# A change to a kernel

A Trainium2 kernel in raw Bass. Each change is traced through the code before it is run; then its result is given, and at the end why.

## The inputs

From the reference program:

~~~python
D_MODEL = 1024
BATCH = 1
SEQ = 512
DEPTH = 2
MLSTM_HEADS = 4
MLSTM_DH = 64
MLSTM_CHUNK = 64
CONV_K = 4
HGRN_HEADS = 4
HGRN_DK = 64
HGRN_DV = 64
HGRN_CHUNK = 32
SWA_Q_HEADS = 8
SWA_KV_HEADS = 2
SWA_DH = 64
WINDOW = 128
ROPE_THETA = 500000.0
ROT_DIM = SWA_DH // 4
D_FF = 4 * D_MODEL
PLE_DIM = 256
EPS = 1e-6
MLSTM_W = MLSTM_HEADS * MLSTM_DH
HGRN_KW = HGRN_HEADS * HGRN_DK
HGRN_VW = HGRN_HEADS * HGRN_DV
SWA_QW = SWA_Q_HEADS * SWA_DH
SWA_KVW = SWA_KV_HEADS * SWA_DH
MIX_W = MLSTM_W + HGRN_VW + SWA_QW
IN_SPLITS = (MLSTM_W, MLSTM_W, MLSTM_W, MLSTM_W, MLSTM_HEADS, MLSTM_HEADS,
             HGRN_KW, HGRN_KW, HGRN_VW, HGRN_VW, SWA_QW, SWA_KVW, SWA_KVW)
IN_W = 4 * MLSTM_W + 2 * MLSTM_HEADS + 2 * HGRN_KW + 2 * HGRN_VW + SWA_QW + 2 * SWA_KVW
N_MEM = 256
HEAD_DIM = 64
ROT_DIM_2 = HEAD_DIM // 4
NEG_INF = -1e30
N_MIXERS = 3
A_HEADS = D_MODEL // HEAD_DIM
A_WIDTH = A_HEADS * HEAD_DIM
A_PATTERNS = ((128, 1), (512, 4), (2048, 16))
A_BLOCK = 64
def setup_inputs(seed=0):
    out = dict(first_inputs(seed))
    for name, value in second_inputs(seed + 1).items():
        if name != "x":
            out[name + "_2"] = value
    return out
def setup_inputs(seed=0):
    import zlib
    import numpy as np
    out = dict(_drawn_inputs(seed))
    spreads = {}
    factors = {'mlstm_conv_b': 6.901,
     'mlstm_norm_g': 3.26,
     'hgrn_lb_logits': 8.0,
     'hgrn_norm_g': 3.203,
     'swa_q_norm_g': 8.0,
     'swa_k_norm_g': 8.0,
     'swa_sinks': 47.648,
     'ple_norm_g': 7.457,
     'ple_post_norm_g': 2.795,
     'b_lam_q1_2': 64.0,
     'b_lam_k1_2': 64.0,
     'b_lam_q2_2': 200.0,
     'b_lam_k2_2': 8.0,
     'b_sub_g_2': 15.405,
     'mix_pre_g_2': 2.777,
     'mix_post_g_2': 3.032,
     'mem_pre_g_2': 3.566,
     'mem_post_g_2': 3.25,
     'ffn_post_g_2': 3.587}
    for name, (base, spread) in spreads.items():
        noise = np.random.default_rng([zlib.crc32(name.encode()), seed]).standard_normal(out[name].shape)
        drawn = base * np.exp(spread * noise) if base else spread * noise
        out[name] = jnp.asarray(drawn.astype(out[name].dtype))
    for name, factor in factors.items():
        out[name] = (out[name] * factor).astype(out[name].dtype)
    return out
~~~

## The kernel

This version passes the check below. Parts that the changes do not touch are left out, as marked.

~~~python
from contextlib import ExitStack
import numpy as np
import concourse.bass as bass
from concourse import mybir
F32 = mybir.dt.float32
F32R = mybir.dt.float32r
I32 = mybir.dt.int32
U8 = mybir.dt.uint8
ALU = mybir.AluOpType
ACT = mybir.ActivationFunctionType
P = 128
S = 512
ST = S // P
# ... lines 14 to 21 left out
BIG = 1e30
KU = 8
RAW, SPLIT = 4, 2
H4, H8 = 256, 512
_O = dict(mq=0, mk=256, mv=512, mo=768, mi=1024, mf=1028, hq=1032, hf=1288, hi=1544, hg=1800,
          sq=2056, sk=2568, sv=2696)
def win_columns():
    r = lambda a, n: list(range(a, a + n))
    cols = r(_O["mq"], 256) + r(_O["mk"], 256) + r(_O["mo"], 256) + r(_O["hq"], 256)
    cols += r(_O["hf"], 256) + r(_O["hg"], 256) + r(_O["sq"], 512)
    cols += r(_O["sk"], 64) * 2 + r(_O["sk"] + 64, 64) * 2
    cols += r(_O["mv"], 256) + r(_O["hi"], 256) + r(_O["sv"], 128)
    cols += r(_O["mi"], 4) + [-1] * 28 + r(_O["mf"], 4) + [-1] * 92
    return cols
T_MQ, T_MK, T_MO, T_HQ, T_HF, T_HG, T_SQ, T_SK, T_MV, T_HI, T_SV, T_GATE = 0, 2, 4, 6, 8, 10, 12, 16, 18, 20, 22, 23
# ... lines 37 to 60 left out
def constants():
# ... lines 62 to 67 left out
    heads = np.zeros((12, 768), np.float32)
    heads[np.arange(768) // 64, np.arange(768)] = 1.0
# ... lines 70 to 74 left out
    band = np.where((k > q) & (k <= q + P), 0.0, -BIG).astype(np.float32)
    delta = np.arange(P)[:, None] - (np.arange(896)[None, :] - 384)
    count = (abs(delta) <= 64) * 1 + ((delta % 4 == 0) & (abs(delta) <= 256)) + ((delta % 16 == 0) & (abs(delta) <= 1024))
# ... lines 78 to 85 left out
    small = np.concatenate([np.eye(P, dtype=np.float32), rot, band, tri, halves, unit8], axis=1)
    return dict(c_small=small, c_heads=heads, c_dilated=dilated,
                c_level=np.ascontiguousarray(level.transpose(1, 0, 2)).reshape(P, 8 * P))
class Counts:
    def __init__(self, eng):
        self.eng, self.n, self.reg, self.per = eng, {}, None, {}
        self.unit = self.next = self.groups = self.squares = 0
        self.per_units = 0
    def count(self, sem, more=1):
        n = self.n[sem.name] = self.n.get(sem.name, 0) + more
        per = self.per.get(sem.name, 0) if self.reg is not None else 0
        return self.reg * per + n if per else n
    def by_unit(self, value, times=1):
        return self.reg * (self.per_units * times) + value if self.reg is not None else value
    def begun(self, value):
        return value > 0 or self.reg is not None
# ... lines 102 to 107 left out
    def pick(self, first, stride):
        return first if self.reg is None else self.reg * stride + first
class _Loop:
    def __init__(self, c, times, per, units):
        self.c, self.times, self.units = c, times, units
        self.per = {sem.name: n for sem, n in per.items()}
        self.fori = c.eng.Fori(0, times)
    def __enter__(self):
        c = self.c
        c.reg = self.fori.__enter__()
        c.per, c.per_units = self.per, self.units
    def __exit__(self, *a):
        self.fori.__exit__(*a)
        c = self.c
        c.reg = None
        for name, per in self.per.items():
            c.n[name] = c.n.get(name, 0) + (self.times - 1) * per
# ... lines 125 to 134 stand in the diff
        sem = lambda name: ctx.enter_context(nc.semaphore(name))
        top = [(nc.sbuf_base + 63) // 64 * 64]
        def place(name, shape, dt=F32, at=None):
            size = int(np.prod(shape[1:])) * (1 if dt == U8 else 4)
            if at is None:
                at, top[0] = top[0], top[0] + (size + 63) // 64 * 64
            return nc.alloc_sbuf_tensor_at(name, shape, dt, offset=at)
        def region(size):
            at, top[0] = top[0], top[0] + size
            return at
        KB = 1024
# ... lines 146 to 155 left out
        v = place("v", [P, ST, D], F32, at_v)
# ... lines 157 to 163 left out
        ident, rot, band, tri = (small[:, a:b] for a, b in ((0, 128), (128, 256), (256, 512), (512, 640)))
# ... lines 165 to 176 left out
        stat_n, stat_d, stat_s = der[:, 32:40], der[:, 40:48], der[:, 48:56]
        eps_big = der[:, 3:4]
        def in_a(name, shape, kb, dt=F32):
            return place(name, shape, dt, at_a + int(kb * KB))
        def in_b(name, shape, kb, dt=F32):
            return place(name, shape, dt, at_b + int(kb * KB))
        pos_i = in_a("pos_i", [P, S], 0, I32)
        ang = in_a("ang", [P, 3, S], 2)
        h_lp = in_a("h_lp", [P, 2, S], 0)
        h_ls = in_a("h_ls", [P, 2, S], 4)
        h_q = in_a("h_q", [P, 2, 2, S], 8)
        h_k = in_a("h_k", [P, 2, 2, S], 16)
        h_key = in_a("h_key", [P, 2, S], 24)
        h_neg = in_a("h_neg", [P, 2, S], 28)
        h_d = in_b("h_d", [P, 4, ST, P], 0)
        h_o1 = in_b("h_o1", [P, 4, 2, P], 8)
        h_o2 = in_b("h_o2", [P, 4, 2, 2 * P], 12)
        m_row = in_b("m_row", [P, 8, S], 0)
        m_end = in_b("m_end", [P, 2, S], 16)
        m_t = in_b("m_t", [P, 2, S], 20)
        m_w = in_b("m_w", [P, 2, S], 24)
        m_s = in_b("m_s", [P, 2, S], 28)
        m_col = in_a("m_col", [P, 16], 0)
        m_den = in_a("m_den", [P, 2, S], 1)
        m_rec = in_a("m_rec", [P, 2, S], 5)
        n_sq = in_a("n_sq", [P, 8, S], 0)
        n_row = in_a("n_row", [16, 2, S], 16)
# ... lines 204 to 210 stand in the diff
        SUM_BANK = 2
        loaded, x_loaded, stored = sem("loaded"), sem("x_loaded"), sem("stored")
        w_landed = [sem(f"w_landed{i}") for i in range(RAW)]
        w_hi_ready, w_lo_ready, unit_done, bank_free = sem("w_hi_ready"), sem("w_lo_ready"), sem("unit_done"), sem("bank_free")
        x_ready, a_hi_ready, a_ready = sem("x_ready"), sem("a_hi_ready"), sem("a_ready")
        h_hi_ready, h_ready = sem("h_hi_ready"), sem("h_ready")
        act_made, f_ready, y_zero = sem("act_made"), sem("f_ready"), sem("y_zero")
        sq_ready, sq_added, sum_ready, root_ready, recip_ready = (
            sem("sq_ready"), sem("sq_added"), sem("sum_ready"), sem("root_ready"), sem("recip_ready"))
        ple_landed, mem_first_landed, mem_landed, pos_landed, dil_landed = sem("ple_landed"), sem("mem_first_landed"), sem("mem_landed"), sem("pos_landed"), sem("dil_landed")
        met = {n: sem(f"met_{n}") for n in ("pe", "act", "dve", "pool")}
# ... lines 222 to 234 left out
        scores_ready, max_ready, exp_ready, norm_ready = sem("scores_ready"), sem("max_ready"), sem("exp_ready"), sem("norm_ready")
        transposed, probs_t_ready, out_ready, out_taken = sem("transposed"), sem("probs_t_ready"), sem("out_ready"), sem("out_taken")
        def col(name, layer=0, k=0):
            base, width = VCOL[name]
            return vec[:, base + layer * width + k:base + layer * width + k + 1]
        def operands(stack, layer):
            return (b_op, a_op) if stack == 1 and layer == 1 else (a_op, b_op)
        def f32(ap):
            return ap.bitcast(F32)
        def half(t, p, cols):
            return t[64 * p:64 * p + 64, cols]
        def qs(q):
            return slice(q * P, (q + 1) * P)
        def swa(layer):
            def scores(h, q, c):
# ... lines 250 to 263 stand in the diff
            return [(slice(0, S), v[:, kt, vc], prob_t[:, h % 2, kt, :], kt == 0, kt == n - 1) for kt in range(n)]
        def dilated():
# ... lines 266 to 275 stand in the diff
                return [(y[r, h, qs(q)], y[r, 8 + h, :])]
            return Attention(8, 2, 0.125, all_keys(ST), scores, None, None,
                             lambda h: [(slice(0, P), pv(h, slice(P * h, P * h + P), ST), o[:, h, :])])
        kv_y = y[:, 8:16, :].rearrange("p t (a s) -> p (t a) s", a=2)
        def cross_attention():
            def scores(h, q, c):
                return [(y[:, 2 * h + i, qs(q)], kv_y[:, 2 * h + i, :]) for i in range(2)]
            return Attention(4, 1, 0.0625, all_keys(2), scores, None, None,
                             lambda h: [(slice(0, P), pv(h, slice(P * t, P * t + P), 2), o[:, t, :])
                                        for t in (2 * h, 2 * h + 1)])
        block = ctx.enter_context(nc.Block())
        @block.sync
        def _(sp):
# ... lines 289 to 304 left out
            for n, kt in STREAM:
                if runs and runs[-1][1] == kt:
                    runs[-1][0] += n
                else:
                    runs.append([n, kt])
            for n, kt in runs:
                turns = n // RAW
                if c.unit == 0:
                    for j in range(RAW):
                        load_unit(j, kt * P)
                    turns -= 1
                if turns:
                    with c.loop(turns, {}, RAW):
                        for j in range(RAW):
                            load_unit(j, kt * P)
# ... lines 320 to 324 left out
        def _(pe):
            c = Counts(pe)
            mm = pe.matmul
            att = dict(n=0, t=0, o=0)
# ... lines 329 to 333 left out
            def unit(op, kt=8, cols=S, ready=None):
# ... lines 335 to 339 left out
                for k in range(kt):
                    if ready is not None:
                        pe.wait_ge(ready, c.count(ready))
                    ks = slice(k * P, (k + 1) * P)
                    for n, (w, t) in enumerate(((w_hi, hi), (w_hi, lo), (w_lo, hi))):
                        last = mm(bank[u % 2][:, 0:cols], w[:, u % SPLIT, ks], t[:, k, 0:cols],
                                  start=(k == 0 and n == 0), stop=(k == kt - 1 and n == 2))
                last.then_inc(unit_done, 1)
                c.unit += 1
            def sum_squares(cols=S):
                pe.wait_ge(sq_added, c.count(sq_added, 8))
                if c.groups > 0:
                    pe.wait_ge(root_ready, c.groups)
                c.groups += 1
                mm(bank[SUM_BANK][:, 0:cols], ones.broadcast_to([P, P]), sq_sum[:, 0:cols],
                   start=True, stop=True).then_inc(sum_ready, 1)
            def values(tiles):
                for t in tiles:
                    if att["t"] - 1 > 0:
                        pe.wait_ge(probs_t_ready, att["t"] - 1)
                    for tb in range(t.shape[-1] // P):
                        last = pe.transpose(bank[T_BANK[att["t"] % 2]][:, qs(tb)], t[:, qs(tb)], ident)
                    last.then_inc(transposed, 1)
                    att["t"] += 1
            def attention(a):
                def scores(g):
                    h, q = a.groups[g]
                    for comp in range(a.comps):
                        n = att["n"]
                        if n - 3 > 0:
                            pe.wait_ge(exp_ready, n - 3)
                        ops = a.scores(h, q, comp)
                        for i, (l, r) in enumerate(ops):
                            last = mm(bank[S_BANK[n % 4]][:, 0:r.shape[-1]], l, r,
                                      start=(i == 0), stop=(i == len(ops) - 1))
                        last.then_inc(scores_ready, 1)
                        att["n"] += 1
                def outputs(h, tiles):
                    if tiles > 0:
                        pe.wait_ge(probs_t_ready, tiles)
                    for rows, mms, _ in a.outputs(h):
                        if att["o"] - 1 > 0:
                            pe.wait_ge(out_taken, att["o"] - 1)
                        for cols, l, r, start, stop in mms:
# ... lines 384 to 397 stand in the diff
                    for i in range(len(a.key_tiles(q))):
# ... lines 399 to 407 stand in the diff
                    last = mm(bank[5][0:rows, :], window(j), n_sq[:, j, :], start=(j == 0), stop=(j == tiles - 1))
                last.then_inc(n_summed, 1)
                pe.wait_ge(n_recip_made, c.since(n_recip_made, 1))
                for j in range(tiles):
                    if j - 1 > 0:
                        pe.wait_ge(n_applied, c.since(n_applied, j - 1))
                    mm(bank[6 + j % 2][:, :], spread(j), n_row[0:rows, 1, :], start=True, stop=True).then_inc(n_spread, 1)
                c.add(n_squared, tiles)
                c.add(n_recip_made, 1)
                c.add(n_applied, tiles)
                meet()
            def head_norm64(tiles):
                head_norm(tiles, 2 * tiles, lambda j: halves[:, 10 - 2 * j:10 - 2 * j + 2 * tiles],
                          lambda j: heads_c[0:2 * tiles, qs(j)])
            def rope(tiles):
                for j, t in enumerate(tiles):
                    if j - 1 > 0:
                        pe.wait_ge(sin_taken, c.since(sin_taken, j - 1))
                    mm(bank[j % 2][:, :], rot, y[:, t, :], start=True, stop=True).then_inc(rotated, 1)
                c.add(sin_taken, len(tiles))
            def load(l):
                sum_squares(MEM)
                pe.wait_ge(lam_made, c.count(lam_made))
                mm(bank[3][:, 0:2], ones.broadcast_to([P, P]), lam_e, start=True, stop=True).then_inc(lam_summed, 1)
# ... lines 432 to 440 left out
            def mlstm():
                for tb in range(ST):
                    mm(bank[5][:, 4 * tb:4 * tb + 4], m_row[0:4, 3, qs(tb)], ident[0:4, 0:4], start=True, stop=True)
                for p in range(2):
                    last = mm(bank[6 + p][:, :], heads_c[0:4, qs(p)], m_row[0:4, 5, :], start=True, stop=True)
                last.then_inc(cols_made, 1)
                meet()
                blocks = [(h, j) for h in range(4) for j in range(ST)]
                def scores(n):
                    h, j = blocks[n]
                    r = slice(64 * (h % 2), 64 * (h % 2) + 64)
                    if j == 0:
                        if 4 * (h - 1) > 0:
                            pe.wait_ge(m_gap_made, c.since(m_gap_made, 4 * (h - 1)))
                        mm(bank[2 + h % 2][:, :], heads_c[0:4, 64 * h:64 * h + 1].broadcast_to([4, P]),
# ... lines 456 to 458 left out
                    mm(bank[n % 2][:, j * P:], y[r, T_MK + h // 2, qs(j)], y[r, T_MQ + h // 2, j * P:],
                       start=True, stop=True).then_inc(m_scored, 1)
                scores(0)
                for n, (h, j) in enumerate(blocks):
                    if n + 1 < len(blocks):
                        scores(n + 1)
                    pe.wait_ge(m_s_made, c.since(m_s_made, n + 1))
                    r = slice(64 * (h % 2), 64 * (h % 2) + 64)
                    w = m_s[:, n % 2, j * P:]
                    num, den = bank[6 - 2 * (h // 2)], bank[7 - 2 * (h // 2)]
                    mm(num[r, j * P:], v[:, j, 64 * h:64 * h + 64], w, start=(j == 0), stop=(j == 3))
                    mm(den[r, j * P:], ones.broadcast_to([P, 64]), w, start=(j == 0), stop=(j == 3)).then_inc(m_summed, 1)
# ... lines 471 to 473 left out
            def hgrn():
                meet()
                for lev in range(10):
                    if lev < 9:
                        pe.wait_ge(h_ops_made, c.since(h_ops_made, lev + 1))
                    for h in range(4):
                        n = 4 * lev + h
                        r = slice(64 * (h % 2), 64 * (h % 2) + 64)
# ... lines 482 to 487 left out
                        if lev == 7:
                            pairs = [(qs(0), qs(0), qs(1)), (qs(1), qs(2), qs(3))]
                        elif lev == 8:
                            late = slice(2 * P, 4 * P)
                            pairs = [(slice(0, 2 * P), qs(0), late), (late, qs(1), late)]
                        else:
                            pairs = [(qs(i), qs(i), qs(i)) for i in range(ST)]
                        for cols, ks, ls in pairs:
                            last = mm(bank[n % 4][:, cols], k_[:, ks], q_[:, ls], start=True, stop=True)
                        last.then_inc(h_scored, 1)
# ... lines 498 to 500 left out
                late = slice(2 * P, 4 * P)
                for h in range(4):
                    r = slice(64 * (h % 2), 64 * (h % 2) + 64)
                    vc = slice(256 + 64 * h, 320 + 64 * h)
                    terms = [(qs(i), i, h_d[:, h, i, :]) for i in range(ST)]
                    terms += [(qs(1), 0, h_o1[:, h, 0, :]), (qs(3), 2, h_o1[:, h, 1, :]),
                              (late, 0, h_o2[:, h, 0, :]), (late, 1, h_o2[:, h, 1, :])]
                    for i, (cols, kt, rhs) in enumerate(terms):
                        last = mm(bank[6 + h // 2][r, cols], v[:, kt, vc], rhs, start=(i == 0),
                                  stop=(i == len(terms) - 1), skip_group_check=True)
                last.then_inc(h_summed, 1)
                meet()
            def mix1(l):
                meet()
                values([y[:, t, :] for t in range(T_MV, T_SV + 1)])
# ... lines 516 to 542 left out
            def proj(l):
                h = operands(1, l)[1]
                pe.wait_ge(h_ready, c.count(h_ready, 2))
                for j in range(8):
                    unit(h, kt=2)
# ... lines 548 to 556 left out
            def mix2(l):
# ... lines 558 to 561 left out
                values([y[:, 16 + t, :] for t in range(8)])
# ... lines 563 to 565 left out
                if l == 1:
                    head_norm(8, 8, lambda j: unit8[:, 7 - j:15 - j], lambda j: ident[0:8, j:j + 1].broadcast_to([8, P]))
            def kv(l):
                h = operands(2, l)[1]
                unit(h, cols=MEM, ready=h_ready)
                for _ in range(3):
                    unit(h, cols=MEM)
                with c.loop(3, {}, 4):
                    for _ in range(4):
                        unit(h, cols=MEM)
# ... lines 576 to 581 left out
            def cross(l):
                meet()
                values([kv_y[:, 8 + t, :] for t in range(8)])
# ... lines 585 to 587 left out
            def ffn2(l):
# ... lines 589 to 591 left out
                def chunk(tiles):
# ... lines 593 to 595 left out
                    for _ in range(8):
                        unit(h, kt=tiles)
# ... lines 598 to 622 left out
        def _(act):
            c = Counts(act)
            f = act.activation
            att = dict(n=0, t=0, o=0, group=[], outs=[])
# ... lines 627 to 631 left out
            widths = [kt * P for n, kt in STREAM for _ in range(n)]
            def split_hi():
# ... lines 634 to 639 left out
                f(w_hi[:, u % SPLIT, 0:widths[u]], w_raw[:, u % RAW, 0:widths[u]], ACT.Copy).then_inc(w_hi_ready, 1)
                c.next += 1
            def step(work=None, before=None):
                split_hi()
                if before is not None:
                    before()
                if work is not None:
# ... lines 647 to 650 left out
            def square(src, cols=S):
# ... lines 652 to 654 left out
                f(sq[:, n % 2, 0:cols], src, ACT.Square).then_inc(sq_ready, 1)
                c.squares += 1
            def root_of_mean(cols=S):
                act.wait_ge(sum_ready, c.count(sum_ready))
                if c.groups > 0:
                    act.wait_ge(recip_ready, c.groups)
                c.groups += 1
                f(root[:, 0:cols], bank[SUM_BANK][:, 0:cols], ACT.Sqrt, bias=eps, scale=1.0 / D).then_inc(root_ready, 1)
            def round_x(dst, k, gain, wait=True):
                if wait:
                    act.wait_ge(x_ready, c.count(x_ready))
                f(dst[0][:, k, :], x[:, k, :], ACT.Copy, scale=gain).then_inc(a_hi_ready, 1)
                square(x[:, k, :])
            def values(n, tok=ST):
                for i in range(n):
                    act.wait_ge(transposed, c.count(transposed))
                    f(v[:, 0:tok, qs(i)], bank[T_BANK[att["t"] % 2]][:, 0:tok * P].rearrange("p (a b) -> p a b", a=tok),
                      ACT.Copy).then_inc(probs_t_ready, 1)
                    att["t"] += 1
            def attention(a):
                def exps(g):
                    h, q = a.groups[g]
                    nk = P * len(a.key_tiles(q))
                    for comp in range(a.comps):
                        n = att["n"]
                        s = n % 8
                        act.wait_ge(max_ready, c.count(max_ready))
                        if n >= 4:
                            if att["group"][n - 4] + 1 > 0:
                                act.wait_ge(transposed, att["group"][n - 4] + 1)
                        last = f(prob[:, n % 4, 0:nk], bank[S_BANK[n % 4]][:, 0:nk], ACT.Exp, bias=stat_n[:, s:s + 1],
                                 scale=a.scale, accum_out=stat_d[:, s:s + 1])
# ... lines 687 to 700 stand in the diff
                    nk = len(a.key_tiles(q))
                    f(prob_t[:, h % 2, 0:nk, qs(q)],
                      bank[T_BANK[att["t"] % 2]][:, 0:nk * P].rearrange("p (a b) -> p a b", a=nk),
                      ACT.Copy).then_inc(probs_t_ready, 1)
                    att["t"] += 1
# ... lines 706 to 711 stand in the diff
                        act.wait_ge(n_clamped, c.since(n_clamped, j + 1))
                    f(n_sq[:, j, :], src(j), ACT.Square, scale=scale).then_inc(n_squared, 1)
                c.add(n_clamped, tiles if clamped else 0)
                act.wait_ge(n_summed, c.count(n_summed))
                f(n_row[0:rows, 0, :], bank[5][0:rows, :], ACT.Sqrt, bias=(eps if bias is None else bias)[0:rows, :],
                  scale=1.0 / width).then_inc(n_root_made, 1)
                meet()
            def load(l):
                act.wait_ge(loaded, 64)
                act.wait_ge(mem_first_landed, 16)
                act.wait_ge(lam_made, c.count(lam_made))
# ... lines 723 to 726 left out
                f(lam_e, bank[3][:, 0:2], ACT.Exp).then_inc(lam_exp, 1)
                f(lb[:, 2:4], lb[:, 0:2], ACT.Sigmoid)
                f(one_lb[:, 2:4], lb[:, 0:2], ACT.Sigmoid, scale=-1.0)
                act.drain()
                f(lb[:, 0:2], lb[:, 0:2], ACT.Copy, scale=0.0).then_inc(lam_exp, 1)
# ... lines 732 to 749 left out
            def tables():
                act.wait_ge(angles_made, c.count(angles_made))
                f(sin_t[:, :], ang[:, 0, :], ACT.Sin)
                f(cos_t[:, :], ang[:, 2, :], ACT.Sin, bias=half_pi, scale=-1.0)
            def mlstm():
                act.wait_ge(cols_made, c.count(cols_made))
                f(m_col[:, :], bank[5][:, 0:16], ACT.Copy)
                for p in range(2):
                    f(m_end[:, p, :], bank[6 + p][:, :], ACT.Copy)
                meet()
                for n in range(16):
# ... lines 761 to 764 left out
                    f(m_w[:, n % 2, j * P:], m_t[:, n % 2, j * P:], ACT.Exp, scale=-1.0).then_inc(m_w_made, 1)
# ... lines 766 to 768 left out
                for p in range(2):
                    f(m_den[:, p, :], bank[7 - 2 * p][:, :], ACT.Abs).then_inc(m_den_made, 1)
                meet()
            def hgrn():
# ... lines 773 to 785 left out
                for p in range(2):
                    f(o[:, 2 + p, :], bank[6 + p][:, :], ACT.Copy)
                meet()
            def mix1(l):
# ... lines 790 to 792 left out
                values(5)
# ... lines 794 to 798 left out
                f(h_neg[:, :, :], y[:, T_HF:T_HF + 2, :], ACT.Sigmoid, scale=-1.0)
# ... lines 800 to 815 left out
            def round_o(stack, l):
                h = operands(stack, l)[1]
                for k in range(DT):
                    f(h[0][:, k, :], o[:, k, :], ACT.Copy).then_inc(h_hi_ready, 1)
# ... lines 820 to 824 left out
            def ffn1(l):
                a, h = operands(1, l)
                def chunk(first=False, last=False):
# ... lines 828 to 833 left out
                    for k in range(8):
                        step((lambda u: round_x(a, k, col("ple_g", l, k))) if last else None)
# ... lines 836 to 838 left out
                chunk(last=True)
            def proj(l):
                h = operands(1, l)[1]
                act.wait_ge(ple_landed, c.count(ple_landed, 16))
                for k in range(2):
                    f(h[0][:, k, :], ple[:, k, :], ACT.Copy).then_inc(h_hi_ready, 1)
# ... lines 845 to 872 left out
            def post(l, name):
                root_of_mean()
                for k in range(8):
                    if name is not None:
                        round_x(a_op, k, col(name[0], name[1], k))
            def mix2(l):
# ... lines 879 to 882 left out
                values(8)
# ... lines 884 to 888 left out
            def kv(l):
                h = operands(2, l)[1]
                act.wait_ge(mem_landed, c.count(mem_landed, 16))
                for k in range(DT):
                    f(h[0][:, k, 0:MEM], mem[:, k, :], ACT.Copy, scale=col("mem_kv", l, k)).then_inc(h_hi_ready, 1)
# ... lines 894 to 903 left out
            def cross(l):
                meet()
                values(8, 2)
# ... lines 907 to 909 left out
            def ffn2(l):
                h = operands(2, l)[1]
                root_of_mean()
                def chunk(tiles, last=False):
                    for j in range(tiles):
# ... lines 915 to 917 left out
                        def hidden(u):
                            act.wait_ge(f_ready, c.count(f_ready))
                            f(h[0][:, j, :], y[:, 20 + j % 2, :], ACT.Copy).then_inc(h_hi_ready, 1)
                        step(silu)
                        step(hidden)
                    for k in range(8):
# ... lines 924 to 926 left out
                        step(squares if last else None)
                with c.loop(2, {f_ready: 8}, 24):
                    chunk(8)
                chunk(6, last=True)
# ... lines 931 to 949 left out
        def _(dve):
            c = Counts(dve)
            tt, ts, stt = dve.tensor_tensor, dve.tensor_scalar, dve.scalar_tensor_tensor
            att = dict(n=0, o=0)
            widths = [kt * P for n, kt in STREAM for _ in range(n)]
# ... lines 955 to 959 left out
            def split_lo():
# ... lines 961 to 964 left out
                w = slice(0, widths[u])
                tt(w_lo[:, u % SPLIT, w], w_raw[:, u % RAW, w], f32(w_hi[:, u % SPLIT, w]), ALU.subtract).then_inc(w_lo_ready, 1)
                c.next += 1
            def step(work):
# ... lines 969 to 971 left out
                work(u, bank[u % 2])
                c.unit += 1
            def recip(dst, cols=S):
                dve.wait_ge(root_ready, c.count(root_ready))
                dve.reciprocal(dst[:, 0:cols], root[:, 0:cols]).then_inc(recip_ready, 1)
                dve.drain()
            def lo_x(dst, k, gain):
                dve.wait_ge(a_hi_ready, c.count(a_hi_ready))
                stt(dst[1][:, k, :], x[:, k, :], gain, f32(dst[0][:, k, :]), ALU.mult, ALU.subtract).then_inc(a_ready, 1)
# ... lines 981 to 985 left out
            def attention(a):
                def maxima(g):
                    h, q = a.groups[g]
                    nk = P * len(a.key_tiles(q))
                    for _ in range(a.comps):
                        n = att["n"]
                        b, s = bank[S_BANK[n % 4]][:, 0:nk], stat_n[:, n % 8:n % 8 + 1]
                        dve.wait_ge(scores_ready, c.count(scores_ready))
                        if a.mask is not None:
                            dve.tensor_tensor_reduce(out=b, in0=b, in1=a.mask(q), scale=1.0, scalar=-3e38,
# ... lines 996 to 999 left out
                        if a.sink is not None:
                            l, hh = a.sink(h)
                            ts(s, s, -a.scale, neg_sink[:, 8 * l + hh:8 * l + hh + 1], ALU.mult, ALU.min).then_inc(max_ready, 1)
                        else:
                            ts(s, s, -a.scale, None, ALU.mult).then_inc(max_ready, 1)
                        att["n"] += 1
                def normalise(g):
                    h, q = a.groups[g]
                    nk = P * len(a.key_tiles(q))
                    dve.wait_ge(exp_ready, c.count(exp_ready, a.comps))
                    ns = [n0 + g * a.comps + i for i in range(a.comps)]
                    for n in ns:
                        d = stat_d[:, n % 8:n % 8 + 1]
                        if a.sink is not None:
# ... lines 1014 to 1019 stand in the diff
                        ts(p0, p0, d0, None, ALU.mult).then_inc(norm_ready, 1)
                    else:
                        p1, d1 = prob[:, ns[1] % 4, 0:nk], stat_d[:, ns[1] % 8:ns[1] % 8 + 1]
                        ts(p1, p1, d1, lam, ALU.mult, ALU.mult)
                        dve.drain()
                        stt(p0, p0, d0, p1, ALU.mult, ALU.subtract).then_inc(norm_ready, 1)
                def take(h):
                    for rows, _, dst in a.outputs(h):
# ... lines 1028 to 1033 stand in the diff
                    maxima(g)
                for g, (h, q) in enumerate(a.groups):
# ... lines 1036 to 1044 stand in the diff
                dve.drain().then_inc(n_recip_made, 1)
                for j in range(tiles):
                    dve.wait_ge(n_spread, c.count(n_spread))
                    apply(j, bank[6 + j % 2])
                meet()
            def rope(tiles):
                for j, t in enumerate(tiles):
                    dve.wait_ge(rotated, c.since(rotated, j + 1))
                    tt(r_t[:, j % 2, :], bank[j % 2][:, :], sin_t[:, :], ALU.mult).then_inc(sin_taken, 1)
                    dve.drain()
                    dve.wait_ge(cos_taken, c.since(cos_taken, j + 1))
                    tt(y[:, t, :], y[:, t, :], r_t[:, j % 2, :], ALU.add)
                c.add(rotated, len(tiles))
                c.add(cos_taken, len(tiles))
            def load(l):
# ... lines 1060 to 1069 left out
                ts(neg_sink, vec[:, b:b + 16], -1.0, None, ALU.mult)
# ... lines 1071 to 1074 left out
                ts(lam, lam_e[:, 0:1], lam_e[:, 1:2], float(0.8 - 0.6 * np.exp(-0.3)), ALU.subtract, ALU.add)
# ... lines 1076 to 1091 left out
            def tables():
# ... lines 1093 to 1096 left out
                ts(r, t, col("inv_freq"), None, ALU.mult)
                dve.drain()
                ts(t, r, float(1 / _TWO_PI), MAGIC, ALU.mult, ALU.add)
                dve.drain()
                ts(t, t, MAGIC, None, ALU.subtract)
# ... lines 1102 to 1105 left out
                ts(r, r, 3.1415925, -3.1415925, ALU.min, ALU.max)
# ... lines 1107 to 1109 left out
            def gates_first(l):
                g = y[32:36, T_GATE, :]
                b = VCOL["f_b"][0] + l
                ts(m_row[0:4, 0, :], g, vec[32:36, b:b + 1], None, ALU.add)
                dve.drain()
                ts(m_row[0:4, 1, :], m_row[0:4, 0, :], 0.0, None, ALU.min)
# ... lines 1116 to 1118 left out
            def gates_second():
# ... lines 1120 to 1131 left out
                ts(row(5), row(5), -1.0, 88.0, ALU.mult, ALU.min)
                dve.drain().then_inc(gates_made, 1)
            def conv(l, t):
                w = lambda j: col("conv_w", l, 4 * j + t)
                u, acc = y[:, T_MQ + t, :], o[:, t, :]
                ts(acc, u, w(3), col("conv_b", l, t), ALU.mult, ALU.add)
                for back in (1, 2, 3):
                    dve.drain()
                    last = stt(acc[:, back:], u[:, :S - back], w(3 - back), acc[:, back:], ALU.mult, ALU.add)
                last.then_inc(conv_made, 1)
            def mlstm():
                meet()
                def gap(n):
# ... lines 1145 to 1148 left out
                    ts(m_t[:, n % 2, j * P:], bank[2 + h % 2][:, j * P:], m_col[:, 4 * j + h:4 * j + h + 1], 0.0,
                       ALU.subtract, ALU.max).then_inc(m_gap_made, 1)
                gap(0)
                for n in range(16):
# ... lines 1153 to 1158 left out
                    stt(m_s[:, n % 2, j * P:], bank[n % 2][:, j * P:], 0.125, m_w[:, n % 2, j * P:],
# ... lines 1160 to 1164 left out
                for p in range(2):
# ... lines 1166 to 1170 left out
                    tt(o[:, p, :], bank[6 - 2 * p][:, :], m_rec[:, p, :], ALU.mult)
                meet()
            def hgrn(l):
                for t in range(2):
                    k = 2 * l + t
                    ts(h_key[:, t, :], h_neg[:, t, :], one_lb[:, k:k + 1], None, ALU.mult)
                    ts(y[:, T_HF + t, :], y[:, T_HF + t, :], one_lb[:, k:k + 1], lb[:, k:k + 1], ALU.mult, ALU.add)
                dve.drain()
                last = ts(y[:, T_HF:T_HF + 2, :], y[:, T_HF:T_HF + 2, :], 2.0 ** -63, None, ALU.max)
                last.then_inc(h_f_made, 1)
                meet()
                def take(lev):
                    for h in range(4):
                        n = 4 * lev + h
                        dve.wait_ge(h_scored, c.since(h_scored, n + 1))
                        b = bank[n % 4]
                        if lev == 7:
                            last = dve.tensor_copy(h_o1[:, h, :, :], b[:, 0:2 * P].rearrange("p (a b) -> p a b", a=2))
                        elif lev == 8:
                            last = dve.tensor_copy(h_o2[:, h, :, :], b[:, :].rearrange("p (a b) -> p a b", a=2))
                        else:
                            m = level[:, min(lev, 7), :].unsqueeze(1).broadcast_to([P, ST, P])
                            last = dve.copy_predicated(h_d[:, h, :, :], m, b[:, :].rearrange("p (a b) -> p a b", a=ST))
                        last.then_inc(h_taken, 1)
                for lev in range(10):
# ... lines 1196 to 1210 left out
                    if lev:
                        take(lev - 1)
                take(9)
# ... lines 1214 to 1247 left out
            def add_to_x(k, final):
                def work(u, b):
                    tt(x[:, k, :], x[:, k, :], b[:, :], ALU.add).then_inc(bank_free, 1)
                    if final is not None:
# ... lines 1252 to 1259 left out
            def ffn1(l):
                a, h = operands(1, l)
                def chunk(last=False):
# ... lines 1263 to 1267 left out
                    for k in range(8):
                        step(add_to_x(k, (a, col("ple_g", l, k)) if last else None))
# ... lines 1270 to 1273 left out
                chunk(last=True)
# ... lines 1275 to 1303 left out
            def post(name, l, gain):
                recip(r_post)
                for k in range(8):
# ... lines 1307 to 1309 left out
                    if k and gain is not None:
                        lo_x(a_op, k - 1, col(gain[0], gain[1], k - 1))
                if gain is not None:
# ... lines 1313 to 1318 left out
            def mix2(l):
# ... lines 1320 to 1327 left out
                if l == 1:
                    cut = 1.8446743e19
                    for j in range(8):
                        ts(n_sq[:, j, :], o[:, j, :], cut, -cut, ALU.min, ALU.max).then_inc(n_clamped, 1)
                    dve.wait_ge(n_root_made, c.count(n_root_made))
                    dve.reciprocal(n_row[0:8, 1, :], n_row[0:8, 0, :])
                    scale = 2.0 ** -32 * (1.0 - float(0.8 - 0.6 * np.exp(-0.3)))
                    ts(e_sq[0:8, 0, :], bank[5][0:8, :], 2.0 ** 64, scale, ALU.is_lt, ALU.mult)
# ... lines 1336 to 1338 left out
                    for j in range(8):
                        dve.wait_ge(n_spread, c.count(n_spread))
                        stt(o[:, j, :], bank[6 + j % 2][:, :], col("sub_g"), o[:, j, :], ALU.mult, ALU.mult).then_inc(n_applied, 1)
# ... lines 1342 to 1406 left out
        def _(pool):
# ... lines 1408 to 1413 left out
            def add_squares(cols=S):
                for k in range(8):
                    n = c.squares
                    pool.wait_ge(sq_ready, c.count(sq_ready))
                    s = sq[:, n % 2, 0:cols]
                    if k == 0:
                        if c.groups > 0:
                            pool.wait_ge(sum_ready, c.groups)
                        pool.tensor_copy(sq_sum[:, 0:cols], s).then_inc(sq_added, 1)
                    else:
                        pool.tensor_tensor(sq_sum[:, 0:cols], sq_sum[:, 0:cols], s, ALU.add).then_inc(sq_added, 1)
                    pool.drain()
                    c.squares += 1
                c.groups += 1
            def rope(tiles):
                for j, t in enumerate(tiles):
# ... lines 1430 to 1436 left out
            def mix1(l):
# ... lines 1438 to 1442 left out
                for n in range(16):
                    j = n % 4
                    pool.wait_ge(m_w_made, c.count(m_w_made))
                    w = m_w[:, n % 2, qs(j)]
# ... lines 1447 to 1460 left out
            def mix2(l):
                meet()
                if l == 0:
                    positions("positions_2")
                    meet()
                    pool.dma_start(dil[:, :], dram["c_dilated"]).then_inc(dil_landed, 16)
# ... lines 1467 to 1508 left out
def units(w, kt=KU):
# ... lines 1510 to 1514 left out
def pack_weights(i):
    out = []
    cols = np.array(win_columns())
# ... lines 1518 to 1535 left out
def pack_vectors(i):
    cols = np.array(win_columns())
# ... lines 1538 to 1577 left out
~~~

## The check

Each version is built for the chip and then run in the instruction-level simulator with its race detector on. The run must end, and the outputs must be finite and agree with the reference within bounds. A version can fail by a data race, a semaphore race, a deadlock, NaN or inf, wrong values, a read of memory that it has not written, or a refusal by the build. The simulator fills memory that was never written with NaN and refuses most reads of bytes that still belong to an earlier tile.

## Change 1, to the kernel above

~~~diff
--- before.py
+++ after.py
@@ -125,10 +125,16 @@
         c.unit += (self.times - 1) * self.units
         c.next += (self.times - 1) * self.units
 class Attention:
-    def __init__(self, heads, comps, scale, key_tiles, scores, mask, sink, outputs):
+    def __init__(self, heads, comps, scale, key_tiles, scores, mask, sink, outputs, values=None, first_tile=0):
         self.heads, self.comps, self.scale = heads, comps, scale
         self.key_tiles, self.scores, self.mask, self.sink, self.outputs = key_tiles, scores, mask, sink, outputs
         self.groups = [(h, q) for h in range(heads) for q in range(ST)]
+        self.values, self.first_tile = values, first_tile
+    def tile(self, g):
+        return g + (max(0, (g - 2) // 8) if self.values else 0)
+    def turned(self, g):
+        h, q = self.groups[g]
+        return h // 2 - 1 if self.values and h and h % 2 == 0 and q == 1 else None
 def build(nc, dram, out):
     ctx = ExitStack()
     with ctx:
@@ -204,7 +210,9 @@
         e_sq = in_a("e_sq", [P, 2, S], 24)
         prob = in_b("prob", [P, 4, S], 0)
         prob_t = in_b("prob_t", [P, 2, ST, S], 8)
+        prob_g = in_b("prob_g", [P, 8, S], 8)
         dil = in_b("dil", [P, 896], 24)
+        o_tok = in_a("o_tok", [P, 8, S], 0)
         r_t = in_a("r_t", [P, 2, S], 20)
         bank = [ctx.enter_context(nc.psum_tensor(f"bank{i}", [P, S], F32)) for i in range(8)]
         S_BANK, T_BANK, O_BANK = (0, 1, 2, 5), (3, 4), (6, 7)
@@ -250,14 +258,9 @@
                 ks = slice(max(q - 1, 0) * P, (q + 1) * P)
                 r = slice(64 * (h % 2), 64 * (h % 2) + 64)
                 return [(y[r, T_SQ + h // 2, qs(q)], y[r, T_SK + h // 4, ks])]
-            def outputs(h):
-                r = slice(64 * (h % 2), 64 * (h % 2) + 64)
-                vc = slice(512 + 64 * (h // 4), 576 + 64 * (h // 4))
-                mm = [(qs(q), v[:, kt, vc], prob_t[:, h % 2, i, qs(q)], i == 0, i == len(kts(q)) - 1)
-                      for q in range(ST) for i, kt in enumerate(kts(q))]
-                return [(r, mm, o[r, 4 + h // 2, :])]
             kts = lambda q: [q - 1, q] if q else [0]
-            return Attention(8, 1, 0.125, kts, scores, lambda q: band if q else band[:, P:], lambda h: (layer, h), outputs)
+            return Attention(8, 1, 0.125, kts, scores, lambda q: band if q else band[:, P:], lambda h: (layer, h), None,
+                             lambda h: slice(512 + 64 * (h // 4), 576 + 64 * (h // 4)), 4)
         def all_keys(n):
             return lambda q: list(range(n))
         def pv(h, vc, n):
@@ -266,10 +269,8 @@
             def scores(h, q, c):
                 r = slice(64 * (h % 2), 64 * (h % 2) + 64)
                 return [(y[r, h // 2, qs(q)], y[r, 8 + h // 2, :])]
-            def outputs(h):
-                r = slice(64 * (h % 2), 64 * (h % 2) + 64)
-                return [(r, pv(h, slice(64 * h, 64 * h + 64), ST), o[r, h // 2, :])]
-            return Attention(16, 1, 0.125, all_keys(ST), scores, lambda q: dil[:, 384 - P * q:896 - P * q], None, outputs)
+            return Attention(16, 1, 0.125, all_keys(ST), scores, lambda q: dil[:, 384 - P * q:896 - P * q], None, None,
+                             lambda h: slice(64 * h, 64 * h + 64))
         def differential():
             def scores(h, q, c):
                 r = slice(64 * c, 64 * c + 64)
@@ -384,14 +385,36 @@
                             last = mm(bank[O_BANK[att["o"] % 2]][rows, cols], l, r, start=start, stop=stop)
                         last.then_inc(out_ready, 1)
                         att["o"] += 1
-                n0, t0 = att["n"], att["t"]
+                def product(g):
+                    h, q = a.groups[g]
+                    pe.wait_ge(probs_t_ready, t0 + a.tile(g) + 1)
+                    if h % 2 == 0 and q == 0 and h >= 4:
+                        pe.wait_ge(out_taken, o0 + g - 8)
+                    dst = bank[O_BANK[h // 2 % 2]][:, P * q + 64 * (h % 2):P * q + 64 * (h % 2) + 64]
+                    kts = a.key_tiles(q)
+                    for i, kt in enumerate(kts):
+                        last = mm(dst, prob_g[:, g % 8, qs(i)], v[:, kt, a.values(h)],
+                                  start=(i == 0), stop=(i == len(kts) - 1))
+                    last.then_inc(out_ready, 1)
+                    att["o"] += 1
+                def turn(p):
+                    pe.wait_ge(out_taken, o0 + 8 * p + 8)
+                    pe.wait_ge(probs_t_ready, att["t"] - 1)
+                    for q in range(ST):
+                        last = pe.transpose(bank[T_BANK[att["t"] % 2]][:, qs(q)], o_tok[:, p, qs(q)], ident)
+                    last.then_inc(transposed, 1)
+                    att["t"] += 1
+                n0, t0, o0 = att["n"], att["t"], att["o"]
                 ahead = 4 // a.comps - 1
                 for g in range(ahead):
                     scores(g)
                 for g, (h, q) in enumerate(a.groups):
                     if g + ahead < len(a.groups):
                         scores(g + ahead)
-                    pe.wait_ge(norm_ready, c.count(norm_ready))
+                    if a.values:
+                        pe.wait_ge(exp_ready, n0 + g + 1)
+                    else:
+                        pe.wait_ge(norm_ready, c.count(norm_ready))
                     if att["t"] - 1 > 0:
                         pe.wait_ge(probs_t_ready, att["t"] - 1)
                     pr = prob[:, (n0 + g * a.comps) % 4, :]
@@ -399,9 +422,18 @@
                         last = pe.transpose(bank[T_BANK[att["t"] % 2]][:, qs(i)], pr[:, qs(i)], ident)
                     last.then_inc(transposed, 1)
                     att["t"] += 1
-                    if q == 0 and h > 0:
+                    if a.values:
+                        if g > 0:
+                            product(g - 1)
+                        if a.turned(g) is not None:
+                            turn(a.turned(g))
+                    elif q == 0 and h > 0:
                         outputs(h - 1, t0 + g)
-                outputs(a.heads - 1, att["t"])
+                if a.values:
+                    product(g)
+                    turn(a.heads // 2 - 1)
+                else:
+                    outputs(a.heads - 1, att["t"])
             def head_norm(tiles, rows, window, spread):
                 pe.wait_ge(n_squared, c.since(n_squared, tiles))
                 for j in range(tiles):
@@ -687,14 +719,27 @@
                         if a.sink is not None:
                             last = f(stat_s[:, s:s + 1], col("sinks", *a.sink(h)), ACT.Exp, bias=stat_n[:, s:s + 1])
                         last.then_inc(exp_ready, 1)
-                        att["group"].append(att["t0"] + g)
+                        att["group"].append(t0 + a.tile(g))
                         att["n"] += 1
-                att["t0"] = att["t"]
+                def turn(p):
+                    act.wait_ge(transposed, c.count(transposed))
+                    f(o[:, a.first_tile + p, :], bank[T_BANK[att["t"] % 2]][:, :], ACT.Copy).then_inc(probs_t_ready, 1)
+                    att["t"] += 1
+                t0, o0 = att["t"], att["o"]
                 exps(0)
                 for g, (h, q) in enumerate(a.groups):
                     if g + 1 < len(a.groups):
                         exps(g + 1)
                     act.wait_ge(transposed, c.count(transposed))
+                    if a.values:
+                        if g >= 8:
+                            act.wait_ge(out_ready, o0 + g - 7)
+                        nk = P * len(a.key_tiles(q))
+                        f(prob_g[:, g % 8, 0:nk], bank[T_BANK[att["t"] % 2]][:, 0:nk], ACT.Copy).then_inc(probs_t_ready, 1)
+                        att["t"] += 1
+                        if a.turned(g) is not None:
+                            turn(a.turned(g))
+                        continue
                     if q == 0 and len(att["outs"]) >= 2:
                         if att["outs"][-2] > 0:
                             act.wait_ge(out_ready, att["outs"][-2])
@@ -706,6 +751,9 @@
                     if q == ST - 1:
                         att["o"] += len(a.outputs(h))
                         att["outs"].append(att["o"])
+                if a.values:
+                    turn(a.heads // 2 - 1)
+                    att["o"] += len(a.groups)
             def head_norm(tiles, rows, src, scale=1.0, width=64, bias=None, clamped=False):
                 for j in range(tiles):
                     if clamped:
@@ -1014,6 +1062,8 @@
                             tt(d, d, stat_s[:, n % 8:n % 8 + 1], ALU.add)
                             dve.drain()
                         dve.reciprocal(d, d)
+                    if a.values:
+                        return
                     dve.drain()
                     p0, d0 = prob[:, ns[0] % 4, 0:nk], stat_d[:, ns[0] % 8:ns[0] % 8 + 1]
                     if a.comps == 1:
@@ -1028,6 +1078,13 @@
                         dve.wait_ge(out_ready, c.count(out_ready))
                         dve.tensor_copy(dst, bank[O_BANK[att["o"] % 2]][rows, :]).then_inc(out_taken, 1)
                         att["o"] += 1
+                def take_group(g):
+                    h, q = a.groups[g]
+                    n, cols = n0 + g, slice(P * q + 64 * (h % 2), P * q + 64 * (h % 2) + 64)
+                    dve.wait_ge(out_ready, c.count(out_ready))
+                    ts(o_tok[:, h // 2, cols], bank[O_BANK[h // 2 % 2]][:, cols], stat_d[:, n % 8:n % 8 + 1], None,
+                       ALU.mult).then_inc(out_taken, 1)
+                    att["o"] += 1
                 n0 = att["n"]
                 ahead = 2 // a.comps
                 for g in range(ahead):
@@ -1036,9 +1093,17 @@
                     normalise(g)
                     if g + ahead < len(a.groups):
                         maxima(g + ahead)
-                    if q == 1 and h > 0:
+                    if a.values:
+                        if g > 1:
+                            take_group(g - 2)
+                    elif q == 1 and h > 0:
                         take(h - 1)
-                take(a.heads - 1)
+                if a.values:
+                    dve.drain()
+                    take_group(g - 1)
+                    take_group(g)
+                else:
+                    take(a.heads - 1)
             def head_norm(tiles, rows, apply):
                 dve.wait_ge(n_root_made, c.count(n_root_made))
                 dve.reciprocal(n_row[0:rows, 1, :], n_row[0:rows, 0, :])
~~~

### Trace

1. The hunks.
- `Attention` gains `values`, `first_tile`, `tile(g)` and `turned(g)`.
- New `prob_g` [P,8,S] at b+8 KiB over `prob_t`, and `o_tok` [P,8,S] at a+0.
- `swa` and `dilated` pass a value-column function instead of `outputs`; `swa` has `first_tile=4`.
- PE: `product` writes 64 columns of `O_BANK`, `turn` transposes `o_tok` into `T_BANK`, and the transposes wait on `exp_ready` instead of `norm_ready`.
- ACT: `group` uses `tile(g)`; it copies into `prob_g`, and `turn` copies into `o`.
- DVE: `normalise` returns after the reciprocal; `take_group` scales PSUM into `o_tok` and increments `out_taken`.

2. Tile numbering. Turns fall at g=9 (p=0), g=17 (p=1), and so on, each after that group's transpose.
- `tile(9)`=9+0, the turn is tile 10, `tile(10)`=10+1=11, `tile(17)`=18, the turn is 19, `tile(18)`=20.
- For `swa` the turns are at g=9, 17, 25 plus the final p=3. `tile(31)`=34, so the final turn is tile 35.
- PE and ACT advance `att["t"]` in the same order, so the `T_BANK` parity agrees.
- `out_ready` and `out_taken` each get one increment per group. ACT adds `len(a.groups)` to its `att["o"]`, and all three engines agree.

3. Space and aliasing.
- `prob_g` is 16 KiB, bytes b+8K to b+24K, ending where `dil` starts. `o_tok` covers a+0 to a+16K, below `r_t` at 20K.
- `o_tok` overlaps `n_sq`, `h_lp`, `h_q`, `m_col` and `m_den`. The phase order and the `meet()` calls around `attention` are left out.
- First reads: `prob_g[:, g%8, qs(i)]` for i<nk is written by ACT's copy of group g. `o_tok[:, p, :]` is filled by the eight groups of heads 2p and 2p+1, 64 columns each, 512 in all.

4. Operands and values.
- `mm(dst, prob_g[...], v[:, kt, values])` has stationary [keys, 128 queries] and moving [keys, 64], giving [queries, 64]. `stat_d` is per query partition, so the scale in `take_group` matches.
- The turn yields [two heads × 64, queries] in `o[:, first_tile+p, :]`, the rows that `o[r, 4 + h // 2, :]` held before.
- Groups in one bank run in sequence. Each `start=True` clears bits and leaves data (the Trainium skill, PSUM — Partial Sum Buffer), so finished columns survive.

5. `T_BANK` and `prob`.
- A transpose of tile t waits for `probs_t_ready >= t-1`, meaning ACT has read tile t-2, the previous user of that bank. `turn` carries the same wait.
- `exps(n)` waits for `transposed >= group[n-4]+1`. For n=14, `tile(10)+1`=12, which includes group 10's transpose, so slot 2 of `prob` is free.
- PE reads `prob` after `exp_ready >= n0+g+1`. In `swa` that increment sits on the later sink `Exp` on ACT's queue.

6. `prob_g` reuse. At g=8 ACT waits for `out_ready >= o0+1`, so `product(0)` has finished with slot 0. `product(g)` waits for `t0+tile(g)+1`, its own copy. Both directions are ordered.

7. Deadlock.
- At PE g=9, `turn(0)` needs `out_taken >= o0+8`, that is `take_group(7)` in DVE iteration 9.
- That iteration first needs `exp_ready` for group 9 and `scores(11)`, issued at PE g=8. It then needs `product(7)`, also issued at g=8.
- `exps(9)` needs `maxima(9)` from DVE iteration 7 and is issued in ACT iteration 8, after copy 7.
- `product(16)` at PE g=17 needs `o0+8`, long met. The final turn needs all takes, which need `product(last)`, issued before it. No cycle forms.

8. `stat_d` on DVE.
- The early `return` drops the `dve.drain()` after `dve.reciprocal(d, d)`. `take_group(g-2)` reads the reciprocal written two iterations earlier.
- With a sink, the drain in the next `normalise` lies between them. Without one, the order rests on a drain in `maxima`, lines 996 to 999, which are left out.
- The tail has an explicit `dve.drain()`.
- Reuse by ACT: `exps(n+8)` waits for `maxima(n+8)`, issued in iteration n+6, while `take_group(n)` is issued in iteration n+2, earlier on DVE's queue.

9. `O_BANK`: is PE's write kept apart from DVE's read of the same bank? Groups 0 to 7 all use `bank[O_BANK[0]]`, bank 6, on all 128 partitions.
- PE iteration 1: `product(0)` writes columns 0:64 and increments `out_ready` to o0+1.
- PE iteration 2: the transpose of group 2 waits for `exp_ready >= n0+3`. Then `product(1)` waits only for `probs_t_ready >= t0+2` and writes columns 128:192.
- DVE iteration 2: `normalise(2)` waits for the same `exp_ready` value, `maxima(4)` follows, then `take_group(0)` waits for `out_ready >= o0+1` and reads bank 6, columns 0:64.
- Could `product(1)` or `product(2)` be ordered after that read? The only `out_taken` wait in `product` is under `h % 2 == 0 and q == 0 and h >= 4`, false for g=1 to 15.
- An indirect chain: the first DVE increment after `take_group(0)` that reaches PE is `max_ready` from `maxima(5)`, through `exps(5)` to PE iteration 5, ahead of `product(4)`. Products 1, 2 and 3 receive nothing from the read.
- The other direction: `take_group(0)` waits for `product(0)` only. `maxima(4)` waits for `scores(4)`, issued at PE g=1, before `product(0)`. Nothing places the read after `product(1)`.
- Both engines are released by the same `exp_ready` value, so the accesses fall close together. The Trainium skill, PSUM — Partial Sum Buffer, states that two engines on one bank × quadrant collide even at disjoint columns, and that guarding must go by bank, not by address.
- The removed `outputs` path had `pe.wait_ge(out_taken, att["o"] - 1)` and alternated banks per output, so the bank being read was never the bank being written. That wait left with the block.
- The same pattern holds at a middle trip: `take_group(12)` reads bank 7 while products 13 to 15 write it. This is an unordered bank conflict between PE and DVE.

10. Remaining bank reuse. `product(16)` waits for `o0+8`, all reads of pair 0, so overwriting the same columns is ordered. At entry, `product(0)` has no `out_taken` wait; it depends on a `meet()` before `attention`, in lines left out.

11. Weighing. Counts, shapes, values and the wait graph hold in steps 2 to 7. Step 9 shows a PE write and a DVE read of bank 6 with no semaphore path in either direction, present from the first `swa` attention and repeated in every head pair. The missing order exists on every schedule. The doubt is whether the detector reports disjoint columns of one bank; the check lists PSUM bank conflicts among data races. The `stat_d` read of step 8 is a lesser candidate of the same class. The forecast is a data race at `take_group(0)` against `product(1)`.

Verdict before the run: it fails with a data race (chance of passing: 27 in 100).

### Result

The version failed with a data race.

~~~text
PsumBankConflict: PSUM bank conflict (core 0): DVE READ(bank6) and the earlier PE WRITE(bank6) both use PSUM bank 6, partitions 0-31, and nothing orders them: the earlier instruction is PE instruction #873 and engine DVE is only synchronized with PE instructions through #868.
Prior Instruction I-1219 :  PE Matmult out=[dt.float32@bank6_set+128:[[512, 128], [1, 64]]] in=[dt.float32@v_59_set+1536:[[4096, 128], [1, 64]], dt.float32@prob_g_99_set+640:[[4096, 128], [1, 128]]] start_tensor_calc=False stop_tensor_calc=True tile_size=(128, 128) tile_position=(0, 0)  update:S[out_ready]++1
Current Instruction I-17444 : DVE TensorScalarPtr wait:S[out_ready]>=1 out=[dt.float32@o_tok_101_set:[[4096, 128], [1, 64]]] in=[dt.float32@bank6_set:[[512, 128], [1, 64]], dt.float32@der_70_set+40:[[64, 128], [1, 1]]] op0=AluOpType.mult reverse0=False op1=AluOpType.bypass reverse1=False apply_transpose=False is_tensor_scalar_addr=False is_scalar_tensor_tensor=False is_tensor_tensor_scan=False negate_second_output=False  update:S[out_taken]++1
~~~

## Trying a fix

Step 9 found it. The DVE read of bank6 is `take_group(0)`, after `out_ready>=1`; PE #873, at bank6+128 with prob_g+640, is `product(1)`'s second matmul, beyond #868. A repair must alternate banks per group and restore the wait `att["o"] - 1` on `out_taken`.

~~~diff
--- before.py
+++ after.py
@@ -389,7 +389,7 @@
                     h, q = a.groups[g]
                     pe.wait_ge(probs_t_ready, t0 + a.tile(g) + 1)
-                    if h % 2 == 0 and q == 0 and h >= 4:
-                        pe.wait_ge(out_taken, o0 + g - 8)
-                    dst = bank[O_BANK[h // 2 % 2]][:, P * q + 64 * (h % 2):P * q + 64 * (h % 2) + 64]
+                    if att["o"] - 1 > 0:
+                        pe.wait_ge(out_taken, att["o"] - 1)
+                    dst = bank[O_BANK[att["o"] % 2]][:, P * q + 64 * (h % 2):P * q + 64 * (h % 2) + 64]
                     kts = a.key_tiles(q)
                     for i, kt in enumerate(kts):
@@ -1083,5 +1083,5 @@
                     n, cols = n0 + g, slice(P * q + 64 * (h % 2), P * q + 64 * (h % 2) + 64)
                     dve.wait_ge(out_ready, c.count(out_ready))
-                    ts(o_tok[:, h // 2, cols], bank[O_BANK[h // 2 % 2]][:, cols], stat_d[:, n % 8:n % 8 + 1], None,
+                    ts(o_tok[:, h // 2, cols], bank[O_BANK[att["o"] % 2]][:, cols], stat_d[:, n % 8:n % 8 + 1], None,
                        ALU.mult).then_inc(out_taken, 1)
                     att["o"] += 1
~~~

`product(g)` now shares a bank only with groups g-2, g-4 and so on, and waits until `take_group(g-2)` has read it. At PE iteration g, `product(g-1)` needs `take_group(g-3)`, from DVE iteration g-1, whose `scores(g+1)` and `product(g-3)` were issued at iteration g-2, so no cycle appears. Both engines count `att["o"]` alike. The remaining risk is a second fault around `o_tok` or the ACT-written `o`, whose neighbouring phases are left out. Chance of passing: 80 in 100.

The patched version passed the check.

The run confirms that the reported conflict is gone and that nothing else fails the check; it was not run on a chip. This is a cure: `product(g)` follows `take_group(g-2)`, the read of its bank. The price is overlap, as the PE gets at most two products ahead of the reads. "A repair must alternate banks per group" is too strong: one bank with a wait for the preceding group's read would also order the accesses.

## Why change 1 failed

The rule comes from the Trainium skill, PSUM — Partial Sum Buffer: two engines on one bank × quadrant collide even at disjoint columns. The kernel before the change was protected by alternating banks per output behind `pe.wait_ge(out_taken, att["o"] - 1)`. A chip is harmed when the accesses overlap: that page reports status 1004 and mostly wrong reads (not run).

The trace in hindsight. The forecast was right, and step 9 decided it by the right cause. One statement in step 11 is false: the printed check does not list PSUM bank conflicts among data races; it names only a data race. Step 9 is also wrong that the wait "left with the block": the diff keeps `outputs(h, tiles)` on the PE with its `pe.wait_ge(out_taken, att["o"] - 1)`, and attentions with `a.values` bypass it by calling `product`.

The result settles step 11's doubt: the detector does report disjoint columns of one bank. The `stat_d` read of step 8 stands unchanged in the patched version, so the check does not object; that says nothing of the chip. Step 8 rested on the left-out part of `maxima`, and steps 3 and 10 on left-out `meet()` calls.

To carry over. When a change packs several matmul outputs into column slices of one PSUM bank and evacuates them slice by slice, check that every PE write is ordered against every access by another engine to that bank in a 32-partition quadrant that both touch. A wait that only protects reuse of the same columns does not give that order.
